# Recurrent mixer, product-key experts and gated closing projection, with RMS norms

A Trainium2 kernel in raw Bass, and a series of changes to it. Each change is traced through the code, then its result is given.

The kernel runs three stages, `mixer`, `experts` and `closing`, and each of the five engine queues issues its share of the stages in that order. In `experts`, matmuls score queries against keys, scalar copies the scores into `tk`, and vector picks the top 16 per half and combines the two halves, for each of eight heads. The first 128 tokens then use expert rows that pool gathers into the four slots of `ug`, while the other 416 tokens use a dense pass over all experts with gates built by matmul. `closing` computes a sigmoid-gated product from matmuls in PSUM pairs 0 to 3, normalizes it, adds it to `h` and normalizes the sum into the output. Cross-engine order comes from named semaphores that producers increment, mostly on completion, and consumers wait on by count, often with an opening `sem_inc` that stands for buffers free at the start.

## The inputs

The reference program's inputs, by name, type and shape:

~~~text
x_prompt: float32 [1, 512, 1024]
x_sample: float32 [8, 4, 1024]
state_ssd: float32 [1, 8, 16, 64, 64]
state_ssd_conv: float32 [1, 8, 3, 1280]
state_lru: float32 [1, 8, 1024]
state_lru_conv: float32 [1, 8, 3, 1024]
p_prompt: float32 [1, 1, 512, 256]
p_sample: float32 [1, 8, 4, 256]
norm_mix: float32 [1, 1024]
w_in: float32 [1, 1024, 4368]
conv_ssd_w: float32 [1, 4, 1280]
conv_ssd_b: float32 [1, 1280]
dt_bias: float32 [1, 16]
a_log: float32 [1, 16]
d_skip: float32 [1, 16]
norm_ssd: float32 [1, 1024]
conv_lru_w: float32 [1, 4, 1024]
conv_lru_b: float32 [1, 1024]
w_rgate: float32 [1, 16, 64, 64]
b_rgate: float32 [1, 1024]
w_igate: float32 [1, 16, 64, 64]
b_igate: float32 [1, 1024]
lru_lambda: float32 [1, 1024]
norm_lru: float32 [1, 1024]
w_out: float32 [1, 2048, 1024]
norm_ffn: float32 [1, 1024]
peer_wq: float32 [1, 1024, 2048]
peer_keys: float32 [1, 8, 2, 128, 128]
peer_u: float32 [1, 16384, 1024]
peer_v: float32 [1, 16384, 1024]
norm_ple_gate: float32 [1, 1024]
w_ple_gate: float32 [1, 1024, 1024]
w_ple_proj: float32 [1, 256, 1024]
norm_ple_out: float32 [1, 1024]
norm_final: float32 [1024]
~~~

## The kernel

This version passes the check below. Parts that the changes do not touch are left out, as marked.

~~~python
import concourse.bass as bass
from concourse import mybir
from contextlib import ExitStack
F32 = mybir.dt.float32
F32R = mybir.dt.float32r
U32 = mybir.dt.uint32
ALU = mybir.AluOpType
ACT = mybir.ActivationFunctionType
AX = mybir.AxisListType
ds = bass.ds
P = 128
D = 1024
ND = D // P
NP = 512
NB, LB = 8, 4
T = NP + NB * LB
HT = T // 2
CW = 4
NH, HD, NS, NG = 16, 64, 64, 2
HG = NH // NG
NC = NP // P
NXS = (D + 2 * NG * NS) // P
NXC = NXS + ND
PADP = CW - 1 + NP
PADT = PADP + NB * (CW - 1 + LB)
NCV = PADT - (CW - 1)
EPS = 1e-6
PH, PK, TK = 8, 128, 16
SP_T = P
DT = T - SP_T
NBK = 5
GB = 4
GT_ = DT // GB
GR = 4
NGR = PK // GR
IDS = PH * TK
MIX_TILES = NXC + 3 * ND
KP = 256 // P
NEG = -1e30
COLS = {}
# ... lines 41 to 46 left out
NCOL = _at
def halves(ap):
    return ap.rearrange("p (h n) -> p h n", h=2)
def plan(nc, start, *specs):
    r = []
    for name, shape, dt in specs:
        n = 4
        for s in shape[1:]:
            n *= s
        assert start + n <= nc.sbuf_usable_end, (name, start, n)
        r.append(nc.alloc_sbuf_tensor_at(name, shape, dt, offset=start))
        start += (n + 31) // 32 * 32
    return r, start
class Shared:
    def __init__(self, nc, ctx):
        self.nc, self.ctx, self.named = nc, ctx, {}
        base = (nc.sbuf_base + 63) // 64 * 64
        (self.h, self.ident, self.ones, self.par, self.epsc), self.free = plan(
            nc, base, ("h", [P, ND, T], F32), ("ident", [P, P], F32), ("ones", [P, P], F32),
            ("par", [P, NCOL], F32), ("epsc", [P, 1], F32))
        self.free = (self.free + 63) // 64 * 64
        self.PS = ctx.enter_context(nc.psum_tensor("PS", [P, 8, 512], F32))
    def sem(self, name):
        if name not in self.named:
            self.named[name] = self.ctx.enter_context(self.nc.semaphore(name))
        return self.named[name]
    def pair(self, s, m=P):
        return self.PS[0:m, 2 * s:2 * s + 2, 0:HT]
    def col(self, name, i, n=1):
        c = COLS[name]
        return self.par[:, c + i:c + i + n]
    def norm_act(self, a, r, src, sq, rstd, ready=None, more=0):
        S = self.sem
        for k in range(ND):
            if r * ND + k >= 2:
                a.wait_ge(S("sq_free"), r * ND + k - 1)
            if ready:
                a.wait_ge(S(ready), more + k + 1)
            a.activation(sq[:, k % 2, :], src[:, k, :], ACT.Square).then_inc(S("sq_ready"), 1)
        a.wait_ge(S("sq_free"), (r + 1) * ND)
        if r >= 1:
            a.wait_ge(S("normed"), r * ND)
        a.activation(halves(rstd[:, :]), self.pair(3), ACT.Sqrt, scale=1.0 / D, bias=self.epsc[:, 0:1]
                     ).then_inc(S("root"), 1)
    def norm_pe(self, pe, r, sq):
        S = self.sem
        for k in range(ND):
            pe.wait_ge(S("sq_ready"), r * ND + k + 1)
            for q in range(2):
                m = pe.matmul(self.pair(3)[:, q, :], self.ones[:, :], sq[:, k % 2, q * HT:(q + 1) * HT],
                              start=(k == 0), stop=(k == ND - 1))
            m.then_inc(S("sq_free"), 1)
    def norm_dve(self, v, r, src, dst, g, rstd):
        S = self.sem
        v.wait_ge(S("root"), r + 1)
        v.reciprocal(rstd[:, :], rstd[:, :]).then_inc(S("rst"), 1)
        v.wait_ge(S("rst"), r + 1)
        for k in range(ND):
            v.scalar_tensor_tensor(out=dst[:, k, :], in0=src[:, k, :], scalar=self.col(g, k), in1=rstd[:, :],
                                   op0=ALU.mult, op1=ALU.mult).then_inc(S("normed"), 1)
def mixer(nc, sh, x, w_xc, w_z, w_gate, w_dt, par, head, w_rg, w_ig, conv_in, s0, lru0, w_out,
# ... lines 108 to 110 left out
    DTV = 27
    def at(name, offset, shape, dt=F32):
        return nc.alloc_sbuf_tensor_at(name, shape, dt, offset=offset)
    top = nc.sbuf_usable_end
    o = sh.free
    SL = ND * T * 4
    def take(n):
        nonlocal o
        r = o
        o += (n + 63) // 64 * 64
        return r
    RB, RC, RD, RE, RF = take(SL), take(NXS * T * 4), take(SL), take(SL), take(SL)
    RG = take(2 * 16 * P * 4)
# ... lines 124 to 133 left out
    W = at("w_ring", RG, [P, 2, 16, P])
# ... lines 135 to 150 left out
    L = at("L", M3, [P, NH, P])
    SC = at("SC", M3 + 8192, [P, NH, P])
# ... lines 153 to 155 left out
    XM = at("XM", M4 + 4096, [32, 2, NB, HD])
# ... lines 157 to 161 left out
    def t5(name, shape):
        nonlocal q5
        n = 4
        for s in shape[1:]:
            n *= s
        r = at(name, q5, shape)
        q5 += (n + 31) // 32 * 32
        assert q5 <= M5 + 12224
        return r
    dts = t5("dts", [NH, T])
    acs = t5("acs", [NH, T])
    ST = t5("ST", [P, HG * HD])
    CB = t5("CB", [P, NG, P])
# ... lines 175 to 191 left out
    def load_w(sp, n0, count, src, K):
        with sp.Fori(0, count // 2) as i:
            for s in range(2):
                if n0:
                    sp.wait_ge(S("mm"), i * 2 + (n0 - 1 + s))
                sp.dma_start(W[:, s, 0:K, :], src[ds(i * 2 + s, 1), :, :, :].rearrange("a p k m -> p (a k) m")
                             ).then_inc(S("wf0" if s == 0 else "wf1"), 16)
    def project(pe, n0, count, K, rhs):
        with pe.Fori(0, count // 2) as i:
            for s in range(2):
                pe.wait_ge(S("wf0" if s == 0 else "wf1"), i * 16 + 16 * (n0 // 2 + 1))
                pe.wait_ge(S("pf0" if s == 0 else "pf1"), i + n0 // 2)
                for k in range(K):
                    for q in range(2):
                        m = pe.matmul(pair(s)[:, q, :], W[:, s, k, :], rhs(k, q),
                                      start=(k == 0), stop=(k == K - 1))
                m.then_inc(S("mm"), 1)
    def cval(s):
        return ctmp[:, s, PADP:PADT].rearrange("p (b t) -> p b t", b=NB)[:, :, 0:LB]
# ... lines 211 to 443 left out
    def scalar(a):
        a.sem_inc(S("act_c"), 4)
        a.wait_ge(S("x_in"), 16)
        a.wait_ge(S("const"), 19)
        sh.norm_act(a, 0, h, sq, rstd)
        def compact(func, count, n0, dst):
            with a.Fori(0, count // 2) as i:
                for s in range(2):
                    a.wait_ge(S("cv"), i * 8 + (4 * (n0 + s + 1) + 8))
                    a.activation(dst[:, ds(i * 2 + s, 1), 0:NP], ctmp[:, s:s + 1, 0:NP], func
                                 ).then_inc(S("act_c"), 1)
                    a.activation(dst[:, ds(i * 2 + s, 1), NP:T].rearrange("p a (b t) -> p (a b) t", b=NB),
                                 cval(s), func).then_inc(S("act_c"), 1)
        def gated(func, n0, dst):
            with a.Fori(0, ND // 2) as i:
                for s in range(2):
                    a.wait_ge(S("mm"), i * 2 + (n0 + s + 1))
                    a.activation(dst[:, ds(i * 2 + s, 1), :].rearrange("p a (h n) -> p (a h) n", h=2), pair(s),
                                 func).then_inc(S("pf0" if s == 0 else "pf1"), 1)
# ... lines 463 to 516 left out
    def vector(v):
        v.sem_inc(S("cv"), 8)
        v.wait_ge(S("par_in"), 16)
        v.wait_ge(S("x_in"), 16)
# ... lines 521 to 525 left out
        with v.Fori(0, NXC // 2) as i:
            for s in range(2):
# ... lines 528 to 534 left out
                v.wait_ge(S("evac"), i * 6 + 3 * (s + 1))
                v.sem_inc(S("pf0" if s == 0 else "pf1"), 1)
                v.wait_ge(S("act_c"), i * 4 + 2 * (s + 1))
                wcol = lambda k: par_sb[:, ds(i * 2 + (COLS["conv_w"] + NXC * k + s), 1)]
# ... lines 539 to 708 left out
def experts(nc, sh, w_q, keys, ut, vn, un):
    S, PS, pair, h, ident = sh.sem, sh.PS, sh.pair, sh.h, sh.ident
    def after_mixer(e):
        for name, n in (("pf0", MIX_TILES // 2), ("pf1", MIX_TILES // 2), ("out_s", 16 * 4)):
            e.wait_ge(S(name), n)
# ... lines 714 to 738 left out
    gates = nc.dram_tensor("gates", [GB, P, PK, GT_], F32, kind="Internal").ap()
    def need(e, name, v):
        if not isinstance(v, int) or v > 0:
            e.wait_ge(S(name), v)
    def num(i, s, per, k):
        return per * s + k if i is None else i * (2 * per) + (per * s + k)
    def blk_tok(b):
        return (b * P, P if b < NBK - 1 else T - (NBK - 1) * P)
    NTK = 79
    def sync(sp):
        after_mixer(sp)
        sp.dma_start(kT[:, :, :], keys).then_inc(S("keys_in"), 16)
        for s in range(2):
            sp.dma_start(W[:, s, :, :], w_q[s, :, :, :]).then_inc(S("wq%d" % s), 16)
        with sp.Fori(0, PH - 1) as i:
            for s in range(2):
                sp.wait_ge(S("qmm"), i * 2 + (s + 1))
                sp.dma_start(W[:, s, :, :], w_q[ds(i * 2 + (s + 2), 1), :, :, :].rearrange("a p k m -> p (a k) m")
                             ).then_inc(S("wq%d" % s), 16)
        with sp.Fori(0, GB // 2) as bb:
            for s in range(2):
                sp.wait_ge(S("gev"), bb * 52 + (26 * (s + 1) + 2))
                sp.dma_start(gates[ds(bb * 2 + s, 1), :, :, :].rearrange("a p i t -> p (a i) t"),
                             stg[:, s, :, :]).then_inc(S("gw%d" % s), 16)
        for s in range(2):
            sp.wait_ge(S("gw%d" % s), 16 * GB // 2)
        def load_u(i, g, c):
            q = c % 2
            need(sp, "uhi", num(i, g, GR, c - 1))
            need(sp, "ulo", num(i, g, GR, c - 1))
            sp.dma_start(Ur[:, q, :, :], ut[ds(num(i, g, GR, c), 1), :, :, :].rearrange("a p k j -> p (a k) j")
                         ).then_inc(S("ur%d" % q), 16)
        def load_v(i, g, c):
            q = c % 2
            need(sp, "vhi", num(i, g, GR, c - 1))
            need(sp, "vlo", num(i, g, GR, c - 1))
            sp.dma_start(Vr[:, q, :], vn[ds(num(i, g, GR * P, c * P), P), :]).then_inc(S("vr%d" % q), 16)
        def load_g(i, g):
            need(sp, "hfd", num(i, g, GR, -GR))
            sp.dma_start(G[:, g % 2, :, :], gates[:, :, ds(num(i, g, GR, 0), GR), :]
                         .rearrange("b p i t -> p b (i t)")).then_inc(S("gi%d" % (g % 2)), 16)
        load_g(None, 0)
        for c in range(GR):
            load_u(None, 0, c)
        for c in range(GR):
            load_u(None, 1, c)
        def step(i, g, last=False):
            if not last:
                load_g(i, g + 1)
            for c in range(GR):
                load_v(i, g, c)
            if not last and last is not None:
                for c in range(GR):
                    load_u(i, g + 2, c)
        for g in range(2):
            step(None, g)
        with sp.Fori(1, NGR // 2 - 1) as i:
            for s in range(2):
                step(i, s)
        step(None, NGR - 2, None)
        step(None, NGR - 1, True)
    def pool(p):
        after_mixer(p)
        p.memset(tk[:, :, NBK - 1, :, :], 0.0).then_inc(S("cst"), 1)
        p.iota(it16[:, :], [[1, TK]], base=0, channel_multiplier=0, allow_small_or_imprecise_dtypes=True
               ).then_inc(S("cst"), 1)
        p.iota(iota[:, :], [[1, PK]], base=0, channel_multiplier=0, allow_small_or_imprecise_dtypes=True
               ).then_inc(S("cst"), 1)
        p.memset(yacc[:, :], 0.0).then_inc(S("cst"), 1)
        p.wait_ge(S("gtc"), NBK)
        with p.Fori(0, GB) as b:
            with p.Fori(0, GT_ // 8) as i:
                for q in range(2):
                    p.wait_ge(S("dvo"), b * 26 + i * 2 + (q + 1))
                    p.tensor_copy(ij8[:, q, :, :], ijg[:, :, ds(b * GT_ + i * 8 + (SP_T + 4 * q), 4)]
                                  ).then_inc(S("ijc"), 1)
        p.wait_ge(S("gmm"), 2 + DT // 4)
        p.wait_ge(S("gev"), 2 + DT // 4)
        for s in range(2):
            p.wait_ge(S("gw%d" % s), 16 * GB // 2)
        def fetch(i, g, src, g0):
            p.wait_ge(S("sdt"), num(i, g, 8, 0))
            p.tensor_copy(ix[:, g % 2, :], idxU[:, ds(num(i, g, 8, -8 * g0), 8)]).then_inc(S("ixc"), 1)
            p.wait_ge(S("ixc"), num(i, g, 1, 1))
            p.sem_inc(S("p_past"), 1)
            for u in range(8):
                p.wait_ge(S("sdt"), num(i, g, 8, u + 5))
                p.sem_inc(S("p_past"), 1)
                p.indirect_dma_start(out=ug[:, u % 4, :], out_offset=None, in_=src,
                                     in_offset=bass.IndirectOffsetOnAxis(ap=ix[:, g % 2, u:u + 1], axis=0)
                                     ).then_inc(S("gt%d" % (u % 4)), 16)
        with p.Fori(0, NGR // 4) as i:
            for s in range(2):
                fetch(i, s, un, 0)
        with p.Fori(0, NGR // 4) as i:
            for s in range(2):
                fetch(i, NGR // 2 + s, vn, NGR // 2)
    def tensor(pe):
        pe.sem_inc(S("scm"), 2)
        sh.norm_pe(pe, 3, sq)
        pe.wait_ge(S("normed"), 4 * ND)
        pe.wait_ge(S("keys_in"), 16)
        for k in range(ND):
            m = pe.transpose(PS[:, 4 + k // 4, (k % 4) * P:(k % 4 + 1) * P], xf[:, k, 0:P], ident[:, :])
        m.then_inc(S("xt"), 1)
        pe.wait_ge(S("xtc"), 2)
        with pe.Fori(0, PH) as i:
            for s in range(2):
                pe.wait_ge(S("wq%d" % s), i * 16 + 16)
                pe.wait_ge(S("qev"), i * 2 + (s + 1))
                for k in range(ND):
                    for q in range(2):
                        m = pe.matmul(pair(s)[:, q, :], W[:, s, k, :], xf[:, k, q * HT:(q + 1) * HT],
                                      start=(k == 0), stop=(k == ND - 1))
                m.then_inc(S("qmm"), 1)
            for s in range(2):
                pe.wait_ge(S("qev"), i * 2 + (s + 3))
                pe.wait_ge(S("tkc"), i * 4 + (2 * s + 2))
                for b in range(NBK):
                    t0, w = blk_tok(b)
                    m = pe.matmul(PS[0:w, 4 + 2 * s + b // 4, (b % 4) * PK:(b % 4 + 1) * PK],
                                  qT[:, s, t0:t0 + w], kT[:, ds(i * 2 + s, 1), :].rearrange("p a k -> p (a k)"), start=True, stop=True)
                m.then_inc(S("scm"), 1)
        for b in range(NBK):
            t0, w = blk_tok(b)
            pe.wait_ge(S("sx"), b + 1)
            if b >= 2:
                pe.wait_ge(S("gtc"), b - 1)
            for q in range(3):
                m = pe.transpose(PS[:, b % 2, q * P:q * P + w], gs[0:w, b % 2, q, :], ident[0:w, 0:w])
            m.then_inc(S("gtp"), 1)
        pe.wait_ge(S("gtc"), NBK)
        pe.sem_inc(S("gmm"), 2)
        with pe.Fori(0, GB) as b:
            with pe.Fori(0, GT_ // 8) as i:
                for q in range(2):
                    pe.wait_ge(S("dvo"), b * 26 + i * 2 + (q + 3))
                    pe.wait_ge(S("gev"), b * 26 + i * 2 + (q + 1))
                    for u in range(4):
                        m = pe.matmul(PS[:, q, u * PK:(u + 1) * PK], Boh[:, q, u, :], Aoh[:, q, u, :],
                                      start=True, stop=True)
                    m.then_inc(S("gmm"), 1)
        pe.wait_ge(S("gev"), 2 + DT // 4)
        def phase_u(i, g):
            for c in range(GR):
                need(pe, "ulo", num(i, g, GR, c + 1))
                need(pe, "glu", num(i, g, GR, c - 3))
                out = PS[:, c, 0:DT]
                for k in range(ND):
                    pe.matmul(out, Uh[:, c, k, :], Xh[:, k, :], start=(k == 0), stop=False)
                    pe.matmul(out, Uh[:, c, k, :], Xl[:, k, :], start=False, stop=False)
                    m = pe.matmul(out, Ul[:, c, k, :], Xh[:, k, :], start=False, stop=(k == ND - 1))
                m.then_inc(S("umm"), 1)
        def phase_v(i, g):
            need(pe, "hlo", num(i, g, GR, GR))
            need(pe, "vlo", num(i, g, GR, GR))
            q = g % 2
            for d in range(ND):
                need(pe, "add", num(i, g, ND, d + 1))
                out = PS[:, 4 + d % 4, 0:DT]
                for c in range(GR):
                    w = slice(d * P, (d + 1) * P)
                    pe.matmul(out, Vh[:, c, w], Hh[:, q, c, :], start=(c == 0), stop=False)
                    pe.matmul(out, Vh[:, c, w], Hl[:, q, c, :], start=False, stop=False)
                    m = pe.matmul(out, Vl[:, c, w], Hh[:, q, c, :], start=False, stop=(c == GR - 1))
                m.then_inc(S("vmm"), 1)
        pe.wait_ge(S("xs"), 2 * ND)
        phase_u(None, 0)
        with pe.Fori(0, NGR // 2 - 1) as i:
            for s in range(2):
                phase_u(i, s + 1)
                phase_v(i, s)
        phase_u(None, NGR - 1)
        phase_v(None, NGR - 2)
        phase_v(None, NGR - 1)
        pe.wait_ge(S("sdt"), 2 * IDS + 8)
        for k in range(ND):
            m = pe.transpose(PS[:, k // 4, (k % 4) * P:(k % 4 + 1) * P], yacc[:, k * P:(k + 1) * P], ident[:, :])
        m.then_inc(S("fin"), 1)
    def scalar(a):
        a.sem_inc(S("tkc"), 4)
        a.sem_inc(S("qev"), 2)
        after_mixer(a)
        sh.norm_act(a, 3, h, sq, rstd)
        a.wait_ge(S("normed"), 4 * ND)
        a.wait_ge(S("cst"), 4)
        for k in range(ND):
            a.copy(Xh[:, k, :], xf[:, k, SP_T:T]).then_inc(S("xs"), 1)
        a.wait_ge(S("xt"), 1)
        for q in range(2):
            a.copy(xtok[:, q * 512:(q + 1) * 512], PS[:, 4 + q, :]).then_inc(S("xtc"), 1)
        with a.Fori(0, PH // 2) as i:
            for hp in range(2):
                for s in range(2):
                    n = 2 * hp + s
                    a.wait_ge(S("qmm"), i * 4 + (n + 1))
                    a.wait_ge(S("scm"), i * 4 + (n + 1))
                    a.copy(halves(qT[:, s, :]), pair(s)).then_inc(S("qev"), 1)
                for s in range(2):
                    n = 2 * hp + s
                    a.wait_ge(S("scm"), i * 4 + (n + 3))
                    a.wait_ge(S("tkd"), i * 2 + (hp + 1))
                    a.copy(tk[:, hp, 0:4, s, :], PS[:, 4 + 2 * s, :].rearrange("p (b k) -> p b k", b=4)
                           ).then_inc(S("tkc"), 1)
                    a.copy(tk[0:32, hp, 4, s, :], PS[0:32, 5 + 2 * s, 0:PK]).then_inc(S("tkc"), 1)
        a.preload_act_table(ACT.Exp)
        a.wait_ge(S("dc"), 1)
        a.activation(best[:, :, :, :].rearrange("p b h k -> p b (h k)"), crep[:, :, 0:IDS], ACT.Exp).then_inc(S("cf"), 1)
        for b in range(NBK):
            t0, w = blk_tok(b)
            a.wait_ge(S("gtp"), b + 1)
            a.copy(ijg[:, :, t0:t0 + w], PS[:, b % 2, 0:3 * P].rearrange("p (q t) -> p q t", q=3)[:, :, 0:w]
                   ).then_inc(S("gtc"), 1)
        a.sem_inc(S("gev"), 2)
        with a.Fori(0, GB // 2) as bb:
            for s in range(2):
                if s == 0:
                    a.wait_ge(S("gw0"), bb * 16)
                else:
                    a.wait_ge(S("gw1"), bb * 16)
                with a.Fori(0, GT_ // 8) as i:
                    for q in range(2):
                        a.wait_ge(S("gmm"), bb * 52 + i * 2 + (26 * s + q + 3))
                        a.copy(stg[:, s, :, ds(i * 8 + 4 * q, 4)].rearrange("p i t -> p t i"),
                               PS[:, q, :].rearrange("p (t i) -> p t i", t=4)).then_inc(S("gev"), 1)
        a.preload_act_table(ACT.Gelu_apprx_tanh)
        def split_u(i, g, c):
            need(a, "ur%d" % (c % 2), num(i, g, 32, 16 * (c // 2 + 1)))
            need(a, "umm", num(i, g, GR, c - 3))
            a.copy(Uh[:, c, :, :], Ur[:, c % 2, :, :]).then_inc(S("uhi"), 1)
        def split_v(i, g, c):
            need(a, "vr%d" % (c % 2), num(i, g, 32, 16 * (c // 2 + 1)))
            need(a, "vmm", num(i, g, ND, 0))
            a.copy(Vh[:, c, :], Vr[:, c % 2, :]).then_inc(S("vhi"), 1)
        def act_u(i, g, c):
            need(a, "umm", num(i, g, GR, c + 1))
            need(a, "hfd", num(i, g, GR, c - 1))
            a.activation(ge[:, c % 2, :], PS[:, c, 0:DT], ACT.Gelu_apprx_tanh).then_inc(S("glu"), 1)
            need(a, "hfd", num(i, g, GR, c + 1))
            need(a, "vmm", num(i, g, ND, -ND))
            a.copy(Hh[:, g % 2, c, :], hf[:, c % 2, :]).then_inc(S("hhi"), 1)
        def step(i, g, u=True, nxt=True):
            for c in range(GR):
                split_v(i, g, c)
                if u:
                    act_u(i, g + 1, c)
            if nxt:
                for c in range(GR):
                    split_u(i, g + 2, c)
        for c in range(GR):
            split_u(None, 0, c)
        for c in range(GR):
            act_u(None, 0, c)
        for c in range(GR):
            split_u(None, 1, c)
        with a.Fori(0, NGR // 4) as i:
            for s in range(2):
                step(i, s)
        a.wait_ge(S("cf"), 2)
        a.activation(coef[:, :], dots[:, :], ACT.Gelu_apprx_tanh).then_inc(S("cf"), 1)
        with a.Fori(0, NGR // 4 - 1) as i:
            for s in range(2):
                step(i, s + NGR // 2)
        step(None, NGR - 2, True, False)
        step(None, NGR - 1, False, False)
    def vector(v):
        v.sem_inc(S("tkd"), 2)
        sh.norm_dve(v, 3, h, xf, "norm_ffn", rstd)
        v.wait_ge(S("xs"), ND)
        for k in range(ND):
            v.tensor_tensor(Xl[:, k, :], xf[:, k, SP_T:T], Xh[:, k, :].bitcast(F32), ALU.subtract
                            ).then_inc(S("xs"), 1)
        v.wait_ge(S("cst"), 4)
        tc = S("tc")
        LOW = -3.0e38
        NS_ = 2 * NBK
        sets = [(b, c) for b in range(NBK) for c in range(2)]
        with v.Fori(0, PH // 2) as i:
            for hp in range(2):
                def done(n):
                    v.wait_ge(tc, i * (2 * NTK) + (hp * NTK + n))
                    v.sem_inc(S("v_past"), 1)
                v.wait_ge(S("tkc"), i * 8 + (4 * hp + 8))
                v.sem_inc(S("v_past"), 1)
                for b, c in sets:
                    v.max(m16[:, b, c, 0:8], tk[:, hp, b, c, :]).then_inc(tc, 1)
                done(NS_)
                for b, c in sets:
                    v.max_index(i16[:, b, c, 0:8], m16[:, b, c, 0:8], tk[:, hp, b, c, :]).then_inc(tc, 1)
                for b, c in sets:
                    v.match_replace(tr[:, b, c, :], m16[:, b, c, 0:8], tk[:, hp, b, c, :], LOW).then_inc(tc, 1)
                done(3 * NS_)
                for b, c in sets:
                    v.max(m16[:, b, c, 8:16], tr[:, b, c, :]).then_inc(tc, 1)
                done(4 * NS_)
                for b, c in sets:
                    v.max_index(i16[:, b, c, 8:16], m16[:, b, c, 8:16], tr[:, b, c, :]).then_inc(tc, 1)
                v.tensor_tensor(cand[:, :, :].rearrange("p b (x y) -> p b x y", x=TK),
                                m16[:, :, 0, :].unsqueeze(3).broadcast_to([P, NBK, TK, TK]),
                                m16[:, :, 1, :].unsqueeze(2).broadcast_to([P, NBK, TK, TK]), ALU.add
                                ).then_inc(tc, 1)
                o_ = 5 * NS_ + 1
                done(o_)
                for b in range(NBK):
                    v.max(b16[:, b, 0:8], cand[:, b, :]).then_inc(tc, 1)
                done(o_ + NBK)
                for b in range(NBK):
                    v.max_index(p16[:, b, 0:8], b16[:, b, 0:8], cand[:, b, :]).then_inc(tc, 1)
                for b in range(NBK):
                    v.match_replace(crep[:, b, :], b16[:, b, 0:8], cand[:, b, :], LOW).then_inc(tc, 1)
                done(o_ + 3 * NBK)
                for b in range(NBK):
                    v.max(b16[:, b, 8:16], crep[:, b, :]).then_inc(tc, 1)
                done(o_ + 4 * NBK)
                for b in range(NBK):
                    v.max_index(p16[:, b, 8:16], b16[:, b, 8:16], crep[:, b, :]).then_inc(tc, 1)
                done(o_ + 5 * NBK)
                hs = ds(i * 2 + hp, 1)
                v.tensor_copy(pos[:, :, hs, :].rearrange("p b a k -> p b (a k)"), p16[:, :, :]).then_inc(tc, 1)
                v.tensor_copy(best[:, :, hs, :].rearrange("p b a k -> p b (a k)"), b16[:, :, :]).then_inc(tc, 1)
                v.tensor_copy(itop[:, :, hs, :, :].rearrange("p b a c k -> p b (a c) k"), i16[:, :, :, :]
                              ).then_inc(tc, 1)
                done(NTK)
                v.sem_inc(S("tkd"), 1)
        dc = S("dc")
        bf = best[:, :, :, :].rearrange("p b h k -> p (b h) k")
        v.tensor_tensor(crep[:, :, 0:IDS].rearrange("p b (h k) -> p b h k", h=PH), best[:, :, :, :],
                        best[:, :, :, 0:1].broadcast_to([P, NBK, PH, TK]), ALU.subtract).then_inc(dc, 1)
        v.wait_ge(S("cf"), 1)
        v.tensor_reduce(gm[:, 0, :], bf, AX.X, ALU.add).then_inc(dc, 1)
        v.wait_ge(dc, 2)
        v.reciprocal(gm[:, 1, :], gm[:, 0, :]).then_inc(dc, 1)
        v.wait_ge(dc, 3)
        v.tensor_tensor(bf, bf, gm[:, 1, :].unsqueeze(2).broadcast_to([P, NBK * PH, TK]), ALU.mult
                        ).then_inc(dc, 1)
        v.wait_ge(dc, 4)
        n = 4
        for b in range(NBK):
            r = b % 2
            if b >= 2:
                v.wait_ge(S("gtp"), b - 1)
            pf = pos[:, b, :, :].rearrange("p h k -> p (h k)")
            v.tensor_scalar(ab_u[:, r, 0, :], pf, 4, None, ALU.logical_shift_right).then_inc(dc, 1)
            v.tensor_scalar(ab_u[:, r, 1, :], pf, TK - 1, None, ALU.bitwise_and).then_inc(dc, 1)
            v.wait_ge(dc, n + 2)
            v.tensor_copy(ab_f[:, r, :, :], ab_u[:, r, :, :]).then_inc(dc, 1)
            v.tensor_copy(gs[:, r, 2, :], best[:, b, :, :].rearrange("p h k -> p (h k)")).then_inc(dc, 1)
            v.wait_ge(dc, n + 4)
            n += 4
            for q in range(2):
                v.tensor_tensor(E[:, :, :], ab_f[:, r, q, :].unsqueeze(2).broadcast_to([P, IDS, TK]),
                                it16[:, :].unsqueeze(1).broadcast_to([P, IDS, TK]), ALU.is_equal
                                ).then_inc(dc, 1)
                v.wait_ge(dc, n + 1)
                e4_ = E[:, :, :].rearrange("p (h k) x -> p h k x", h=PH)
                v.tensor_tensor(e4_, e4_, itop[:, b, :, q, :].unsqueeze(2).broadcast_to([P, PH, TK, TK]),
                                ALU.mult).then_inc(dc, 1)
# ... lines 1096 to 1104 left out
            v.wait_ge(dc, n)
            v.sem_inc(S("sx"), 1)
        v.sem_inc(S("dvo"), 2)
        v.wait_ge(S("gtc"), NBK)
        with v.Fori(0, GB) as b:
# ... lines 1110 to 1119 left out
        def split_u(i, g, c):
            need(v, "uhi", num(i, g, GR, c + 1))
            v.tensor_tensor(Ul[:, c, :, :], Ur[:, c % 2, :, :], Uh[:, c, :, :].bitcast(F32), ALU.subtract
                            ).then_inc(S("ulo"), 1)
        def split_v(i, g, c):
            need(v, "vhi", num(i, g, GR, c + 1))
            v.tensor_tensor(Vl[:, c, :], Vr[:, c % 2, :], Vh[:, c, :].bitcast(F32), ALU.subtract
                            ).then_inc(S("vlo"), 1)
# ... lines 1128 to 1140 left out
        def add_v(i, g, d):
            need(v, "vmm", num(i, g, ND, d + 1))
            v.tensor_tensor(h[:, d, SP_T:T], h[:, d, SP_T:T], PS[:, 4 + d % 4, 0:DT], ALU.add
                            ).then_inc(S("add"), 1)
        def row(i, g, u, part):
            q = u % 4
            need(v, "gt%d" % q, num(i, g, 32, 16 * (u // 4 + 1)))
            if part == 0:
                v.tensor_tensor_reduce(ug[:, q, :], ug[:, q, :], xtok[:, :], 1.0, 0.0, ALU.mult, ALU.add,
                                       d8[:, g % 2, u:u + 1]).then_inc(S("sdt"), 1)
            else:
                need(v, "sdt", num(i, g, 8, u + 8))
                v.scalar_tensor_tensor(out=yacc[:, :], in0=ug[:, q, :],
                                       scalar=coef[:, ds(num(i, g, 8, u - IDS), 1)], in1=yacc[:, :],
                                       op0=ALU.mult, op1=ALU.add).then_inc(S("sdt"), 1)
        def step(i, g, part, u=True, nxt=True):
# ... lines 1157 to 1164 left out
                    if nxt:
                        split_u(i, g + 2, d // 2)
                    row(i, g, GR + d // 2, part)
            if part == 0:
                v.wait_ge(S("sdt"), num(i, g, 8, 16))
                v.tensor_copy(dots[:, ds(num(i, g, 8, 0), 8)], d8[:, g % 2, :]).then_inc(S("fin2"), 1)
        v.sem_inc(S("add"), 4)
        v.sem_inc(S("sdt"), 8)
        for c in range(GR):
            split_u(None, 0, c)
        for c in range(GR):
            gate_u(None, 0, c)
        for c in range(GR):
            split_u(None, 1, c)
        with v.Fori(0, NGR // 4) as i:
            for s in range(2):
                step(i, s, 0)
        v.wait_ge(S("fin2"), NGR // 2)
        v.sem_inc(S("cf"), 1)
        v.wait_ge(S("cf"), 3)
        v.tensor_tensor(coef[:, :], coef[:, :], gd[:, :], ALU.mult).then_inc(S("cf"), 1)
        v.wait_ge(S("cf"), 4)
        with v.Fori(0, NGR // 4 - 1) as i:
            for s in range(2):
                step(i, s + NGR // 2, 1)
        step(None, NGR - 2, 1, True, False)
        step(None, NGR - 1, 1, False, False)
        v.wait_ge(S("fin"), 1)
        for k in range(ND):
            v.tensor_tensor(h[:, k, 0:P], h[:, k, 0:P], PS[:, k // 4, (k % 4) * P:(k % 4 + 1) * P], ALU.add
                            ).then_inc(S("fo"), 1)
    return sync, pool, tensor, scalar, vector
def closing(nc, sh, pT, w_ple, y):
    S, pair, h = sh.sem, sh.pair, sh.h
    (hn, mv, pe_in, W, gbuf, sq, rstd), _ = plan(
        nc, sh.free, ("hn", [P, ND, T], F32), ("mv", [P, ND, T], F32), ("pe_in", [P, KP, T], F32),
        ("w_ple_ring", [P, 2, ND + KP, P], F32), ("gbuf", [P, 2, T], F32), ("sq_c", [P, 2, T], F32),
        ("rstd_c", [P, T], F32))
    def sync(sp):
        sp.wait_ge(S("fo"), ND)
        sp.dma_start(pe_in[:, :, :], pT).then_inc(S("ple_in"), 16)
        for s in range(2):
            sp.dma_start(W[:, s, :, :], w_ple[s, :, :, :]).then_inc(S("wp%d" % s), 16)
        with sp.Fori(0, ND // 2 - 1) as i:
            for s in range(2):
                sp.wait_ge(S("plm"), i * 2 + (s + 1))
                sp.dma_start(W[:, s, :, :], w_ple[ds(i * 2 + (s + 2), 1), :, :, :].rearrange("a p k m -> p (a k) m")
                             ).then_inc(S("wp%d" % s), 16)
        for k in range(ND):
            sp.wait_ge(S("normed"), 6 * ND + k + 1)
            sp.dma_start(y[:, k, :], hn[:, k, :]).then_inc(S("y_out"), 16)
        sp.wait_ge(S("y_out"), 16 * ND)
        sp.wait_ge(S("out_s"), 16 * 4)
    def pool(p):
        pass
    def tensor(pe):
        sh.norm_pe(pe, 4, sq)
        pe.wait_ge(S("normed"), 5 * ND)
        pe.wait_ge(S("ple_in"), 16)
        with pe.Fori(0, ND // 2) as i:
            for s in range(2):
                pe.wait_ge(S("wp%d" % s), i * 16 + 16)
                pe.wait_ge(S("plg"), i * 2 + (s + 1))
                for k in range(ND):
                    for q in range(2):
                        pe.matmul(pair(s)[:, q, :], W[:, s, k, :], hn[:, k, q * HT:(q + 1) * HT],
                                  start=(k == 0), stop=(k == ND - 1))
                pe.wait_ge(S("plp"), i * 2 + (s + 1))
                for k in range(KP):
                    for q in range(2):
                        m = pe.matmul(pair(2 + s)[:, q, :], W[:, s, ND + k, :], pe_in[:, k, q * HT:(q + 1) * HT],
                                      start=(k == 0), stop=(k == KP - 1))
                m.then_inc(S("plm"), 1)
        pe.wait_ge(S("plp"), ND + 2)
        sh.norm_pe(pe, 5, sq)
        sh.norm_pe(pe, 6, sq)
    def scalar(a):
        a.wait_ge(S("fo"), ND)
        sh.norm_act(a, 4, h, sq, rstd)
        a.sem_inc(S("plg"), 2)
        a.preload_act_table(ACT.Sigmoid)
        with a.Fori(0, ND // 2) as i:
            for s in range(2):
                a.wait_ge(S("plm"), i * 2 + (s + 1))
                a.wait_ge(S("plp"), i * 2 + (s + 1))
                a.activation(halves(gbuf[:, s, :]), pair(s), ACT.Sigmoid).then_inc(S("plg"), 1)
        sh.norm_act(a, 5, mv, sq, rstd, "plp", 2)
        sh.norm_act(a, 6, h, sq, rstd, "res")
    def vector(v):
        v.wait_ge(S("fo"), ND)
        sh.norm_dve(v, 4, h, hn, "norm_plg", rstd)
        v.sem_inc(S("plp"), 2)
        with v.Fori(0, ND // 2) as i:
            for s in range(2):
                v.wait_ge(S("plg"), i * 2 + (s + 3))
                v.tensor_tensor(mv[:, ds(i * 2 + s, 1), :].rearrange("p a (h n) -> p (a h) n", h=2),
                                halves(gbuf[:, s, :]), pair(2 + s), ALU.mult).then_inc(S("plp"), 1)
        sh.norm_dve(v, 5, mv, mv, "norm_plo", rstd)
        for k in range(ND):
            v.wait_ge(S("normed"), 5 * ND + k + 1)
            v.tensor_tensor(h[:, k, :], h[:, k, :], mv[:, k, :], ALU.add).then_inc(S("res"), 1)
        sh.norm_dve(v, 6, h, hn, "norm_fin", rstd)
    return sync, pool, tensor, scalar, vector
def build(nc, x, w_xc, w_z, w_gate, w_dt, par, head, w_rg, w_ig, conv_in, s0, lru0, w_out, w_q, keys, ut, vn, un,
          pT, w_ple, y, ssd_p, ssd_s, conv_o, lru_o):
    with ExitStack() as ctx:
        sh = Shared(nc, ctx)
        stages = (mixer(nc, sh, x, w_xc, w_z, w_gate, w_dt, par, head, w_rg, w_ig, conv_in, s0, lru0, w_out,
                        ssd_p, ssd_s, conv_o, lru_o),
                  experts(nc, sh, w_q, keys, ut, vn, un),
                  closing(nc, sh, pT, w_ple, y))
        block = ctx.enter_context(nc.Block())
        @block.sync
        def _(sp):
            for stage in stages:
                stage[0](sp)
        @block.gpsimd
        def _(g):
            for stage in stages:
                stage[1](g)
        @block.tensor
        def _(pe):
            for stage in stages:
                stage[2](pe)
        @block.scalar
        def _(a):
            for stage in stages:
                stage[3](a)
        @block.vector
        def _(v):
            for stage in stages:
                stage[4](v)
def layout(i):
    import numpy as np
    g = {k: np.asarray(v) for k, v in i.items()}
    fm = lambda a: np.ascontiguousarray(a.T.reshape(-1, P, a.shape[0]).transpose(1, 0, 2))
    tiles = lambda w: np.ascontiguousarray(
        w.reshape(w.shape[0] // P, P, w.shape[1] // P, P).transpose(2, 1, 0, 3))
    vec = lambda a: a.reshape(-1, P).T
    d = {}
    d["x"] = fm(np.concatenate([g["x_prompt"][0], g["x_sample"].reshape(-1, D)]))
    w = g["w_in"][0]
    s1, s2 = D, D + NXS * P
    s3, s4 = s2 + NH, s2 + NH + D
    d["w_xc"] = tiles(np.concatenate([w[:, s1:s2], w[:, s4:]], axis=1))
    d["w_z"] = tiles(w[:, :s1])
    d["w_gate"] = tiles(w[:, s3:s4])
# ... lines 1312 to 1337 left out
OUTS = {"y": (P, ND, T), "ssd_p": (P, HG * HD), "ssd_s": (P, HG, NB, HD), "conv_o": (P, NXC, 27),
        "lru_o": (P, ND, 1 + NB)}
def kernel(**inputs):
# ... lines 1341 to 1345 left out
    args = {n: nc.dram_tensor(n, a.shape, mybir.dt.from_np(a.dtype), kind="ExternalInput").ap() for n, a in d.items()}
    args |= {n: nc.dram_tensor(n, s, F32, kind="ExternalOutput").ap() for n, s in OUTS.items()}
# ... lines 1348 to 1361 left out
~~~

## The check

Each version is built for the chip and then run in the instruction-level simulator with its race detector on. The run must end, and the outputs must be finite and agree with the reference within bounds. A version can fail by a data race (a PSUM bank conflict among them), a semaphore race, a deadlock, NaN or inf, wrong values, a read of memory that it has not written, or a refusal by the build. The simulator fills memory that was never written with NaN and refuses most reads of bytes that still belong to an earlier tile.

## Change 1, to the kernel above

This one passes the check and is taken as given; a later change starts from it.

~~~diff
--- before.py
+++ after.py
@@ -1008,7 +1008,6 @@
         for k in range(ND):
             v.tensor_tensor(Xl[:, k, :], xf[:, k, SP_T:T], Xh[:, k, :].bitcast(F32), ALU.subtract
                             ).then_inc(S("xs"), 1)
-        v.wait_ge(S("cst"), 4)
         tc = S("tc")
         LOW = -3.0e38
         NS_ = 2 * NBK
@@ -1017,9 +1016,9 @@
             for hp in range(2):
                 def done(n):
                     v.wait_ge(tc, i * (2 * NTK) + (hp * NTK + n))
-                    v.sem_inc(S("v_past"), 1)
+                    v.wait_ge(S("cst"), 4)
                 v.wait_ge(S("tkc"), i * 8 + (4 * hp + 8))
-                v.sem_inc(S("v_past"), 1)
+                v.wait_ge(S("cst"), 4)
                 for b, c in sets:
                     v.max(m16[:, b, c, 0:8], tk[:, hp, b, c, :]).then_inc(tc, 1)
                 done(NS_)
~~~

## Change 2, on top of change 1

This one passes the check and is taken as given; a later change starts from it.

~~~diff
--- before.py
+++ after.py
@@ -820,10 +820,9 @@
             p.wait_ge(S("sdt"), num(i, g, 8, 0))
             p.tensor_copy(ix[:, g % 2, :], idxU[:, ds(num(i, g, 8, -8 * g0), 8)]).then_inc(S("ixc"), 1)
             p.wait_ge(S("ixc"), num(i, g, 1, 1))
-            p.sem_inc(S("p_past"), 1)
             for u in range(8):
                 p.wait_ge(S("sdt"), num(i, g, 8, u + 5))
-                p.sem_inc(S("p_past"), 1)
+                p.wait_ge(S("cst"), 4)
                 p.indirect_dma_start(out=ug[:, u % 4, :], out_offset=None, in_=src,
                                      in_offset=bass.IndirectOffsetOnAxis(ap=ix[:, g % 2, u:u + 1], axis=0)
                                      ).then_inc(S("gt%d" % (u % 4)), 16)
~~~

## Change 3, on top of change 2

~~~diff
--- before.py
+++ after.py
@@ -920,7 +920,6 @@
         after_mixer(a)
         sh.norm_act(a, 3, h, sq, rstd)
         a.wait_ge(S("normed"), 4 * ND)
-        a.wait_ge(S("cst"), 4)
         for k in range(ND):
             a.copy(Xh[:, k, :], xf[:, k, SP_T:T]).then_inc(S("xs"), 1)
         a.wait_ge(S("xt"), 1)
@@ -1007,6 +1006,7 @@
         for k in range(ND):
             v.tensor_tensor(Xl[:, k, :], xf[:, k, SP_T:T], Xh[:, k, :].bitcast(F32), ALU.subtract
                             ).then_inc(S("xs"), 1)
+        v.wait_ge(S("cst"), 4)
         tc = S("tc")
         LOW = -3.0e38
         NS_ = 2 * NBK
@@ -1233,7 +1233,6 @@
                         m = pe.matmul(pair(2 + s)[:, q, :], W[:, s, ND + k, :], pe_in[:, k, q * HT:(q + 1) * HT],
                                       start=(k == 0), stop=(k == KP - 1))
                 m.then_inc(S("plm"), 1)
-        pe.wait_ge(S("plp"), ND + 2)
         sh.norm_pe(pe, 5, sq)
         sh.norm_pe(pe, 6, sq)
     def scalar(a):
~~~

The change removes scalar's wait on cst, restores vector's wait on cst before the top-k loop, and removes the tensor engine's wait on plp before norm_pe for round 5. Two things are to be checked: whether pool's memset of tk is ordered before scalar's copies into tk, and whether vector's last read of pair(3) is ordered before norm_pe's first matmul into pair(3).

Pool's `p.memset(tk[:, :, NBK - 1, :, :], 0.0)` zeroes block 4 of `tk` on all partitions. Scalar's `a.copy(tk[0:32, hp, 4, s, :], PS[0:32, 5 + 2 * s, 0:PK])` writes block 4 on partitions 0-31. On the first trip, with hp = 0 and s = 0, scalar waits on the mixer counts, the norm counts, `xt`, `qmm`, `scm` and `tkd`. Pool's memset itself comes after the same mixer counts. The tensor engine's waits behind `qmm` and `scm` name weights, keys, `sq_ready`, `normed`, `xtc`, `qev` and `tkc`. `tkd` must reach 1, and vector's `v.sem_inc(S("tkd"), 2)` precedes its restored wait on `cst`. No link reaches the memset, so it may land after the copy and erase the scores of tokens 512 to 543.

Vector's eighth multiply is the last reader of `pair(3)` before round 5 and raises `plp` to 10. The tensor loop's final wait asks for 8, and the first `Square` of round 5 asks for 3, so this is a second fault. It lies in `closing`, behind `experts` on every queue, so the race on `tk` is met first.

Verdict: it fails with a data race.

Result: the version failed with a data race.

~~~text
RaceCondition: Single-core race (core 0)
WRITE(tk_122) without proper synchronization with prior op WRITE(tk_122) which is Pool instruction #85, but this WRITE is only synchronized with Pool instructions through #84.
Prior Instruction I-812 :  PL Memset wait:S[out_s]>=64 out=[dt.float32@tk_122_set+1024:[[2560, 128], [1280, 2], [1, 256]]] mode=Const constant=0  update:S[cst]++1
Current Instruction I-3979 : ACT TensorCopy out=[dt.float32@tk_122_set+1024:[[2560, 32], [1, 128]]] in=[dt.float32@PS_set+2560:[[4096, 32], [1, 128]]]  update:S[tkc]++1
~~~

## Change 4, to the kernel above

~~~diff
--- before.py
+++ after.py
@@ -820,10 +820,9 @@
             p.wait_ge(S("sdt"), num(i, g, 8, 0))
             p.tensor_copy(ix[:, g % 2, :], idxU[:, ds(num(i, g, 8, -8 * g0), 8)]).then_inc(S("ixc"), 1)
             p.wait_ge(S("ixc"), num(i, g, 1, 1))
-            p.sem_inc(S("p_past"), 1)
             for u in range(8):
                 p.wait_ge(S("sdt"), num(i, g, 8, u + 5))
-                p.sem_inc(S("p_past"), 1)
+                p.wait_ge(S("cst"), 4)
                 p.indirect_dma_start(out=ug[:, u % 4, :], out_offset=None, in_=src,
                                      in_offset=bass.IndirectOffsetOnAxis(ap=ix[:, g % 2, u:u + 1], axis=0)
                                      ).then_inc(S("gt%d" % (u % 4)), 16)
@@ -1008,7 +1007,6 @@
         for k in range(ND):
             v.tensor_tensor(Xl[:, k, :], xf[:, k, SP_T:T], Xh[:, k, :].bitcast(F32), ALU.subtract
                             ).then_inc(S("xs"), 1)
-        v.wait_ge(S("cst"), 4)
         tc = S("tc")
         LOW = -3.0e38
         NS_ = 2 * NBK
~~~

The change drops both increments of p_past in pool's fetch, adds a wait on cst before each indirect_dma_start, and removes vector's wait on cst before the top-k loop. Two things are to be checked: whether vector's reads of tk, it16, iota and yacc are ordered after pool's writes to them, and whether ix is written and the ug slot released before each gather starts.

Scalar keeps `a.wait_ge(S("cst"), 4)` ahead of its eight copies into `Xh`, and each copy adds 1 to `xs`. Vector's `v.wait_ge(S("xs"), ND)` asks for 8 before vector adds anything to `xs` itself, so all eight come from scalar. Passing it means that scalar saw `cst` at 4, hence both memsets and both iotas are complete. Vector's use of `tk`, `it16`, `iota` and `yacc` follows that line on its queue. The first `v.max` also needs `tkc` at 8, which is scalar's opening 4 plus four copies behind the same `cst` wait.

In `fetch`, group G's copy into `ix` is number G + 1, and the `ixc` wait asks for G + 1 before any gather. The copy itself waits for `sdt` at 8G, so the rows of group G - 2, whose gathers read that half of `ix`, are finished. Gather n waits for `sdt` at n + 5. The opening 8 plus the n - 3 rows through row n - 4 give that number, so the slot's last reader is done. The added `cst` wait needs only pool's own four increments, and no printed line waits on `p_past`.

Verdict: it passes the check.

Result: the version passed the check.

## Change 5, on top of change 4

~~~diff
--- before.py
+++ after.py
@@ -1007,6 +1007,7 @@
         for k in range(ND):
             v.tensor_tensor(Xl[:, k, :], xf[:, k, SP_T:T], Xh[:, k, :].bitcast(F32), ALU.subtract
                             ).then_inc(S("xs"), 1)
+        v.wait_ge(S("cst"), 4)
         tc = S("tc")
         LOW = -3.0e38
         NS_ = 2 * NBK
@@ -1233,7 +1234,6 @@
                         m = pe.matmul(pair(2 + s)[:, q, :], W[:, s, ND + k, :], pe_in[:, k, q * HT:(q + 1) * HT],
                                       start=(k == 0), stop=(k == KP - 1))
                 m.then_inc(S("plm"), 1)
-        pe.wait_ge(S("plp"), ND + 2)
         sh.norm_pe(pe, 5, sq)
         sh.norm_pe(pe, 6, sq)
     def scalar(a):
~~~

The change restores vector's wait on cst before the top-k loop and removes the tensor engine's wait on plp between the w_ple_ring matmul loop and norm_pe for round 5. Two things are to be checked: whether pool can bring cst to 4 without waiting on anything vector does later, and whether vector's last read of pair(3) is ordered before norm_pe writes pair(3).

In `experts`, pool starts with `after_mixer(p)`, which waits on `pf0`, `pf1` and `out_s`, the mixer's counts. It then issues two memsets and two iotas, with no wait between them, and each adds 1 to `cst`. The mixer stage stands ahead of `experts` on vector's queue, so the restored wait at 4 closes no circle.

`pair(3)` is PSUM banks 6 and 7. In `closing`, vector reads it when s = 1, for the last time in the eighth multiply, which raises `plp` from 9 to 10, counting the opening 2. The tensor engine's last wait on `plp`, at i = 3 and s = 1, asks for 8, which is six multiplies. The first matmul of `norm_pe` for round 5 then waits only for `sq_ready` at 41. Scalar's first `Square` of round 5 supplies that after `plp` reaches 3, one multiply, and `sq_free` reaches 39, which round 4 already gave. So after the eighth `Sigmoid`, vector may be reading bank 6 while the first matmul of round 5 writes it. The Trainium skill's PSUM page states that such a pair on one bank and quadrant collides without arbitration.

Verdict: it fails with a data race.

Result: the version failed with a data race.

~~~text
PsumBankConflict: PSUM bank conflict (core 0): PE WRITE(PS) and the earlier DVE READ(PS) both use PSUM bank 6, partitions 0-31, and nothing orders them: the earlier instruction is DVE instruction #3100 and engine PE is only synchronized with DVE instructions through #3098. Two engines may not access one 2048-byte PSUM bank within the same 32-partition quadrant at the same time, reads included and whether or not their bytes overlap (here partitions 0-127 on DVE and 0-127 on PE): the bank is one single-ported RAM per partition and the hardware does not arbitrate. On trn2 the NEFF runs to completion and NRT reports TRAINIUM_NC_ERROR_TYPE_PSUM_COLLISION (NRT_EXEC_COMPLETED_WITH_ERR, code 1004), a colliding read can return corrupted data and a colliding Activation or DVE write is mostly dropped; measured for every pairing of a PE write, an Activation read or write and a DVE read or write in one block, clean across quadrants and across banks. Order the two with a semaphore wait, or put them on different banks. (neuron-cc's scheduler fences such pairs, in a pass concourse does not run; Tile serializes the accesses to each PSUM bank.)
[cut]
~~~
